# A change to a kernel

A Trainium2 kernel in raw Bass. Each change is traced through the code before it is run; then its result is given, and at the end why.

## The inputs

From the reference program:

~~~python
D_MODEL = 1024
BATCH = 1
SEQ = 1024
DEPTH = 2
HEAD_DIM = 64
POOL_WIDTH = D_MODEL // 4
POOL_WINDOWS = (2, 4, 8, 16)
N_POOL_GROUPS = len(POOL_WINDOWS)
POOL_GC = POOL_WIDTH // N_POOL_GROUPS
ATTN_WIDTH = D_MODEL - POOL_WIDTH
N_ATTN_HEADS = ATTN_WIDTH // HEAD_DIM
DIL_PATTERNS = ((128, 1), (512, 4), (2048, 16))
HEADS_PER_PATTERN = N_ATTN_HEADS // len(DIL_PATTERNS)
ROT_DIM = HEAD_DIM // 4
ROPE_THETA = 500000.0
BLK = 128
D_FF = 4 * D_MODEL
PLE_DIM = 256
EPS = 1e-6
DEPTH_2 = 1
ATT_HEAD_DIM = 64
D_ATT = D_MODEL // 2
N_ATT_HEADS = D_ATT // ATT_HEAD_DIM
D_CONV = D_MODEL // 2
N_CONV_GROUPS = 8
CONV_WIDTH = 31
Q_BLOCK = 128
LN_EPS = 1e-5
GATE_INIT_STD = 0.02
DEEPNORM_ALPHA = (2 * DEPTH_2) ** 0.25
DEEPNORM_BETA = (8 * DEPTH_2) ** -0.25
IN_WIDTHS = (D_ATT, D_ATT, D_ATT, D_ATT, D_CONV, D_CONV, D_CONV, D_MODEL, D_MODEL)
D_IN = sum(IN_WIDTHS)
_first_inputs = second_inputs
_narrow_inputs = second_inputs
_drawn_inputs = setup_inputs
def setup_inputs(seed=0):
    out = dict(first_inputs(seed))
    for name, value in second_inputs(seed + 1).items():
        if name != "x":
            out[name + "_2"] = value
    return out
def setup_inputs(seed=0):
    import zlib
    import numpy as np
    out = dict(_drawn_inputs(seed))
    spreads = {}
    factors = {'norm1': 4.762,
     'pool_scale': 5.034,
     'norm3': 200.0,
     'norm2': 8.0,
     'p': 4.289,
     'w_gate': 6.149,
     'w_ple': 4.282}
    for name, (base, spread) in spreads.items():
        noise = np.random.default_rng([zlib.crc32(name.encode()), seed]).standard_normal(out[name].shape)
        drawn = base * np.exp(spread * noise) if base else spread * noise
        out[name] = __import__('jax').numpy.asarray(drawn.astype(out[name].dtype))
    for name, factor in factors.items():
        out[name] = (out[name] * factor).astype(out[name].dtype)
    return out
~~~

## The kernel

This version passes the check below. Parts that the changes do not touch are left out, as marked.

~~~python
import math
import numpy as np
import concourse.bass as bass
from concourse import mybir
F32 = mybir.dt.float32
F32R = mybir.dt.float32r
I32 = mybir.dt.int32
ALU = mybir.AluOpType
ACT = mybir.ActivationFunctionType
P = 128
KC = 8
S = 1024
HALF = 512
ROUND = 12582912.0
TWO_PI = 2.0 * math.pi
PI_A = 6.28125
PI_B = float(np.float32(np.round((TWO_PI - PI_A) * 2 ** 20) / 2 ** 20))
PI_C = float(np.float32(TWO_PI - PI_A - PI_B))
BIG = 1.0e30
W_IN, W_OUT, FFN, GATE = 0, 20, 28, 92
PANELS = 108
BLOCKS = 4
HN1, CAT, HN2, HID, HN3, PLE = 0, 8, 16, 24, 56, 64
SOURCES = 66
COMBINE = 14
ROTARY_STEPS, FFN_STEPS = 24, 8
STEPS = ROTARY_STEPS + BLOCKS * FFN_STEPS
TABLE_SIN, TABLE_COS = 9, 11
UNITS = 32
GROUPS = 3
GLU, QKV, Z_ATT, G_ATT, Z_CONV, G_CONV, W_OUT2, PANELS2 = 0, 8, 20, 24, 40, 44, 60, 68
XN, ATT, CONV, MERGED = 0, 8, 12, 16
TAPS = 31
LN_MEAN1 = 3
LN_CENTRED1 = LN_MEAN1 + 2
LN_VAR1 = LN_MEAN1 + 5 + 4
LN_SCALED1 = LN_VAR1 + 2
SMALL = 9
CAP = 40.0
TILES = [(hd, half, kb, max(0, kb * P - half * HALF)) for hd in range(8) for half in range(2)
         for kb in range(4 * half + 3, -1, -1)]
DIAGONAL = [kb // 4 == half for _, half, kb, _ in TILES]
FIRST = [kb == 4 * half + 3 for _, half, kb, _ in TILES]
LAST = [kb == 0 for _, _, kb, _ in TILES]
GROUP = [2 * hd + half for hd, half, _, _ in TILES]
def in_pattern(x, g):
    if g == 1:
        return x.rearrange("p (n i r) -> p r n i", n=2, i=128, r=4)
    if g == 2:
        return x.rearrange("p (i r) -> p r i", i=64, r=16)
    return x
def like_pattern(x, g):
    if g == 1:
        return x.rearrange("p (r n i) -> p r n i", r=4, n=2, i=128)
    if g == 2:
        return x.rearrange("p (r i) -> p r i", r=16, i=64)
    return x
def has_prev(g, j):
    return (g == 0 and j > 0) or (g == 1 and j % 2 == 1)
def two_blocks(nc, x, p, positions, norm1, w_in, pool_w, pool_scale, w_out, norm2, w_up, w_down,
# ... lines 61 to 63 left out
    DEPTH = norm1.shape[0]
    X = KC
    N1, S1 = X + DEPTH * PANELS, DEPTH * SOURCES + KC
    L1 = DEPTH * 3
    D = x.shape[2]
    SCALE = 64 ** -0.5
    ALPHA = 2 ** 0.25
    assert DEPTH == 2
    cursor = [-(-nc.sbuf_base // 64) * 64]
    def place(name, shape, dt=F32, at=None):
        size = 4 * int(np.prod(shape[1:]))
        offset = cursor[0] if at is None else at
        if at is None:
            cursor[0] += -(-size // 32) * 32
        return nc.alloc_sbuf_tensor_at(name, shape, dt, offset=offset)
    TILE = 4 * S
# ... lines 80 to 82 left out
    P_hi = place("P_hi", [P, KC, S], F32R)
    P_lo = place("P_lo", [P, KC, S], F32R)
# ... lines 85 to 93 left out
    tmp = place("tmp", [P, S])
# ... lines 95 to 97 left out
    ident = place("ident", [P, P])
# ... lines 99 to 103 left out
    pool_bd = place("pool_bd", [P, 2, P])
    gains = place("gains", [P, 3, KC])
    pool_gain = place("pool_gain", [P, 2])
# ... lines 107 to 120 left out
    qk = place("qk", [P, 4, S], at=at_Q)
    v_tok = place("v_tok", [P, 2, 8, P], at=at_Q + 4 * TILE)
# ... lines 123 to 129 left out
    x_raw = place("x_raw", [P, 8, D], at=at_Q + 6 * TILE)
# ... lines 131 to 158 left out
    stat_sum = place("stat_sum", [P, S], at=at_rope)
    spare = place("spare", [P, S], at=at_rope + TILE)
    ring = [nc.alloc_psum_tensor(f"ring{i}", [P, S], F32) for i in range(2)]
    aux = [nc.alloc_psum_tensor(f"aux{i}", [P, S], F32) for i in range(2)]
    sem = nc.alloc_semaphore
    x_loaded = sem("x_loaded")
    const_loaded = sem("const_loaded")
    small_loaded = sem("small_loaded")
    gains_loaded = sem("gains_loaded")
# ... lines 168 to 170 left out
    consts_made = sem("consts_made")
# ... lines 172 to 174 left out
    panel_done = sem("panel_done")
# ... lines 176 to 178 left out
    scored = sem("scored")
    probs_turned = sem("probs_turned")
    attended = sem("attended")
# ... lines 182 to 192 left out
    source_ready = sem("source_ready")
    cleared = sem("cleared")
    masked = sem("masked")
    max_ready = sem("max_ready")
    probs_taken = sem("probs_taken")
# ... lines 198 to 205 left out
    v_taken = sem("v_taken")
    exped = sem("exped")
    attn_taken = sem("attn_taken")
# ... lines 209 to 251 left out
    x_d = x.rearrange("o (t q) d -> (o q) t d", q=P)
    pool_w_d = pool_w.rearrange("l (c e) i o -> l c e i o", e=2)
# ... lines 254 to 258 left out
    def _(sp):
        sp.dma_start(pos_int[:], positions.partition_broadcast(P).rearrange("p o s -> p (o s)")).then_inc(const_loaded, 16)
        sp.dma_start(rate[:], rates).then_inc(const_loaded, 16)
        sp.dma_start(final_gain[:], final_norm.rearrange("(k q) -> q k", q=P)).then_inc(const_loaded, 16)
        sp.dma_start(gains[:, 0], norm1[0].rearrange("(k q) -> q k", q=P)).then_inc(gains_loaded, 16)
        for t in range(8):
            sp.dma_start(x_raw[:, t], x_d[:, t]).then_inc(x_loaded, 16)
        small_loads = [(bias2[:], b_in_2[0].rearrange("(k q) -> q k", q=P)),
                       (conv_par[:, 0], conv_b_2[0].rearrange("(k q) -> q k", q=P)),
                       (conv_par[:, 1], conv_ln_g_2[0].rearrange("(k q) -> q k", q=P)),
# ... lines 269 to 271 left out
        assert len(small_loads) == SMALL
        def panel(n, slot, src, kc=KC):
            sp.wait_ge(w_ready, (n - X) * 2 + 1)
            sp.dma_start(w_raw[:, slot, 0:kc], src).then_inc(raw_loaded[slot], 16)
        with sp.Fori(0, DEPTH) as l:
            N0 = X + l * PANELS
            sp.wait_ge(source_ready, l * SOURCES + KC)
            for i, norm in enumerate((norm1[DEPTH - 1], norm2[l], norm3[l])):
                sp.dma_start(gains[:, i], norm.rearrange("(k q) -> q k", q=P)).then_inc(gains_loaded, 16)
            sp.dma_start(pool_gain[:], pool_scale[l].rearrange("(k q) -> q k", q=P)).then_inc(gains_loaded, 16)
            sp.wait_ge(consts_made, 1)
            for c in range(2):
                for e in range(2):
                    sp.dma_start(pool_bd[64 * e:64 * e + 64, c, 64 * e:64 * e + 64], pool_w_d[l][c, e]).then_inc(gains_loaded, 16)
            def exchange(f):
                g, i = (f - 2) // 6, (f - 2) % 6
                if f < 2 or i >= 4:
                    return
                if i == 0:
                    sp.wait_ge(slot_free, N0 + f + 1)
                else:
                    sp.wait_ge(rotated, l * 12 + 4 * g + i)
                for lo in (0, 64):
                    sp.dma_start(tmp[lo:lo + 8], qk[lo + 8:lo + 16, i]).then_inc(swapped, 16)
                    sp.dma_start(tmp[lo + 8:lo + 16], qk[lo:lo + 8, i]).then_inc(swapped, 16)
            for f in range(20):
                c = f if f < 2 else 2 + ((f - 2) % 6 // 2) * 6 + (f - 2) // 6 * 2 + f % 2
                panel(N0 + max(f - 1, 0), f % 2, w_in_d[l][:, :, c * P:(c + 1) * P])
                exchange(f - 3)
            for f in range(8):
                panel(N0 + W_OUT + f - 1, f % 2, w_out_d[l][:, :, f * P:(f + 1) * P])
                if f < 3:
                    exchange(W_OUT - 3 + f)
# ... lines 305 to 326 left out
        def panel2(m, src, f, kc=KC):
            panel(N1 + m - 1, m % 2, src[:, :, f * P:(f + 1) * P], kc)
# ... lines 329 to 354 left out
    def _(pool):
        done, base = 0, 0
        def settled():
            nonlocal done
            done += 1
            pool.wait_ge(mix_step, base + done)
# ... lines 361 to 397 left out
        before = done
        one = ones[:, 0:1].rearrange("p (a b) -> p a b", a=1)
        def split(n, used, nth, slot, kc=KC):
            pool.wait_ge(raw_loaded[slot], nth)
            pool.wait_ge(panel_done, used)
            for part in range(2):
                ks = slice(part * kc // 2, (part + 1) * kc // 2)
                g.tensor_tensor(w_hi[:, slot, ks], w_raw[:, slot, ks], one.broadcast_to([P, kc // 2, P]), ALU.mult).then_inc(w_hi_ready, 1)
                pool.wait_ge(w_hi_ready, (n - X) * 2 + part + 1)
                g.tensor_tensor(w_lo[:, slot, ks], w_raw[:, slot, ks], w_hi[:, slot, ks].bitcast(F32), ALU.subtract).then_inc(w_ready, 1)
        MIX = 19
        with pool.Fori(0, DEPTH) as l:
            N0, R0 = X + l * PANELS, l * (PANELS * 8)
            def layer_split(f, b=0, kc=KC):
                split(N0 + b * 16 + f, N0 + b * 16 + max(f - 1, 0), R0 + b * 128 + 16 * (f // 2 + 1), f % 2, kc)
# ... lines 413 to 417 left out
            def window(dst, src, w, part=slice(0, P)):
                g.tensor_tensor(dst[part, 0:w], src[part, 0:w], ones[part, 0:w], ALU.mult).then_inc(mix_step, 1)
                settled()
                g.tensor_tensor(dst[part, w:S], src[part, w:S], src[part, 0:S - w], ALU.add).then_inc(mix_step, 1)
                settled()
# ... lines 423 to 450 left out
        def split2(m, kc=KC):
            split(N1 + m, N1 + m - 1, (N1 - X) * 8 + 16 * (m // 2 + 1), m % 2, kc)
# ... lines 453 to 461 left out
        for s in range(len(TILES) + 3):
            for i, buf, slots, cut in ((s - 1, soft, 4, z_soft_cut), (s - 2, stick, 2, z_weight_cut)):
                if 0 <= i < len(TILES) and DIAGONAL[i]:
                    pool.wait_ge(z_soft if buf is soft else z_weighed, i + 1)
                    o = buf[:, i % slots, TILES[i][3]:TILES[i][3] + P]
                    g.affine_select(out=o, in_=o, compare_op=ALU.is_ge, fill=0.0, base=-1, pattern=[[1, P]], channel_multiplier=-1)\
# ... lines 468 to 471 left out
    def _(pe):
        t = nc.tensor
        pe.wait_ge(consts_made, 2)
        def product(n, slot, src_hi, src_lo, kc, ready):
            for k in range(kc):
                if k == kc // 2:
                    pe.wait_ge(w_ready, (n - X) * 2 + 3)
                pe.wait_ge(source_ready, ready + k + 1)
                for half in range(2):
                    cols = slice(half * HALF, half * HALF + HALF)
                    o = ring[slot][:, cols]
                    t.matmul(o, w_hi[:, slot, k], src_hi[:, k, cols], start=(k == 0), stop=False)
                    t.matmul(o, w_hi[:, slot, k], src_lo[:, k, cols], start=False, stop=False)
                    mm = t.matmul(o, w_lo[:, slot, k], src_hi[:, k, cols], start=False, stop=(k == kc - 1))
            return mm
        def panel(n, used, slot, src_hi, src_lo, ready, kc=KC):
            pe.wait_ge(w_ready, (n - X) * 2 + 2)
            pe.wait_ge(slot_free, used)
            product(n, slot, src_hi, src_lo, kc, ready).then_inc(panel_done, 1)
        def sum_squares(sumsq, n_summed):
            pe.wait_ge(summed, n_summed)
            for half in range(2):
                mm = t.matmul(aux[0][:, half * HALF:half * HALF + HALF], ones[:], sumsq[:, half * HALF:half * HALF + HALF], start=True, stop=True)
            mm.then_inc(stat_done, 1)
        pe.wait_ge(x_loaded, 16 * 8)
        for k in range(KC):
            if k >= 2:
                pe.wait_ge(slot_free, k - 1)
            for b in range(8):
                mm = t.transpose(ring[k % 2][:, b * P:b * P + P], x_raw[:, b, k * P:k * P + P], ident[:])
            mm.then_inc(panel_done, 1)
        pe.wait_ge(slot_free, KC)
        with pe.Fori(0, DEPTH) as l:
            N0, S0 = X + l * PANELS, l * SOURCES
            A0 = l * (GROUPS * UNITS)
            def layer_panel(f, src_hi, src_lo, source, b=0, kc=KC):
                panel(N0 + b * 16 + f, N0 + b * 16 + max(f - 1, 0), f % 2, src_hi, src_lo, S0 + (b * 8 if source == HID else 0) + source, kc)
            def turn_v(g, i):
                pe.wait_ge(slot_free, N0 + 2 + 6 * g + 4 + i + 1)
                if g or i:
                    pe.wait_ge(v_taken, l * 6 + 2 * g + i)
                if g:
                    pe.wait_ge(attn_taken, l * (GROUPS * UNITS // 2) + g * UNITS // 2)
                for j in range(8):
                    mm = t.transpose(aux[0][:, j * P:j * P + P], v_feat[:, i, j * P:j * P + P], ident[:])
                mm.then_inc(v_turned, 1)
            def attention(g):
                A = A0 + g * UNITS
                pe.wait_ge(slot_free, N0 + 2 + 6 * (g + 1))
                pe.wait_ge(rotated, l * 12 + 4 * g + 4)
                pe.wait_ge(v_taken, l * 6 + 2 * g + 2)
                for s in range(UNITS + 3):
                    if s < UNITS:
                        c, j, e = s // 16, s // 2 % 8, s % 2
                        rows_ = slice(64 * e, 64 * e + 64)
                        first = j - 1 if has_prev(g, j) else j
                        if s >= 2:
                            pe.wait_ge(masked, A + s - 1)
                        o = ring[0][:, HALF * (s % 2):HALF * (s % 2) + (j + 1 - first) * P]
                        t.matmul(o, qk[rows_, c, j * P:j * P + P], qk[rows_, 2 + c, first * P:(j + 1) * P],
                                 start=True, stop=True).then_inc(scored, 1)
                    u = s - 2
                    if 0 <= u < UNITS:
                        j = u // 2 % 8
                        pe.wait_ge(exped, A + u + 1)
                        if u >= 2:
                            pe.wait_ge(probs_taken, A + u - 1)
                        for b in range(2 if has_prev(g, j) else 1):
                            mm = t.transpose(ring[1][:, HALF * (u % 2) + b * P:HALF * (u % 2) + b * P + P],
                                             tmp[:, 256 * (u % 2) + b * P:256 * (u % 2) + b * P + P], ident[:])
                        mm.then_inc(probs_turned, 1)
                    u = s - 3
                    if 0 <= u < UNITS:
                        c, j, e = u // 16, u // 2 % 8, u % 2
                        rows_ = slice(64 * e, 64 * e + 64)
                        pe.wait_ge(probs_taken, A + u + 1)
                        pair = u // 2
                        if pair >= 2 and e == 0:
                            pe.wait_ge(attn_taken, l * (GROUPS * UNITS // 2) + g * (UNITS // 2) + pair - 1)
                        o = aux[0][rows_, HALF * (pair % 2):HALF * (pair % 2) + P]
                        blocks = (j - 1, j) if has_prev(g, j) else (j,)
                        for b, jj in enumerate(blocks):
                            mm = t.matmul(o, v_tok[:, c, jj, rows_], tmp[:, HALF + 256 * (u % 2) + b * P:HALF + 256 * (u % 2) + b * P + P],
                                          start=(b == 0), stop=(b == len(blocks) - 1))
                        mm.then_inc(attended, 1)
            sum_squares(sumsq_P, l * 24 + 8)
            for f in range(2):
                layer_panel(f, P_hi, P_lo, HN1)
            for g in range(GROUPS):
                for i in range(6):
                    layer_panel(2 + 6 * g + i, P_hi, P_lo, HN1)
                    if i == 5:
                        turn_v(g, 0)
                turn_v(g, 1)
                attention(g)
            pe.wait_ge(mix_done, l + 1)
            pe.wait_ge(gains_loaded, (l + 1) * (16 * 8) + 16)
            pe.wait_ge(masked, A0 + GROUPS * UNITS)
            pe.wait_ge(probs_taken, A0 + GROUPS * UNITS)
            for c in range(2):
                for half in range(2):
                    cols = slice(half * HALF, half * HALF + HALF)
                    mm = t.matmul(ring[c][:, cols], pool_bd[:, c], pool_u[:, c, cols], start=True, stop=True)
                mm.then_inc(pooled, 1)
            for i, where in enumerate((aux[0], aux[1], ring[0], ring[1], aux[0], aux[1])):
                if i == 0:
                    pe.wait_ge(attn_taken, (l + 1) * (GROUPS * UNITS // 2))
                    pe.wait_ge(exped, A0 + GROUPS * UNITS)
                if i in (2, 3):
# ... lines 581 to 600 left out
            def turn_p(c):
                if c == 0:
                    pe.wait_ge(p_loaded, (l + 1) * 16)
                else:
                    pe.wait_ge(p_taken, l * 2 + 1)
                for b in range(8):
                    mm = t.transpose(aux[0][:, b * P:b * P + P], p_raw[:, b, c * P:c * P + P], ident[:])
                mm.then_inc(p_turned, 1)
# ... lines 609 to 624 left out
        def panel2(m, src_hi, src_lo, source, kc=KC):
            panel(N1 + m, N1 + m - 1, m % 2, src_hi, src_lo, S1 + source, kc)
# ... lines 627 to 629 left out
        def turn_v2(i):
            pe.wait_ge(slot_free, N1 + QKV + 8 + i + 1)
            if i >= 1:
                pe.wait_ge(v2_taken, i)
            for j in range(8):
                mm = t.transpose(aux[0][:, j * P:j * P + P], v2_feat[:, j * P:j * P + P], ident[:])
            mm.then_inc(v2_turned, 1)
# ... lines 637 to 643 left out
        def z_bank(i, col):
            return ring[i % 4 // 2][:, HALF * (i % 2) + col:HALF * (i % 2) + HALF]
# ... lines 646 to 679 left out
        def ln_sum(src, n):
            pe.wait_ge(ln_step, n)
            for half in range(2):
                mm = t.matmul(aux[1][:, half * HALF:half * HALF + HALF], ones[:], src[:, half * HALF:half * HALF + HALF], start=True, stop=True)
            mm.then_inc(ln_summed, 1)
        for f in range(4):
            panel2(Z_ATT + f, P_hi, P_lo, XN)
        for f in range(8):
            panel2(G_ATT + 2 * f, P_hi, P_lo, XN)
            panel2(G_ATT + 2 * f + 1, branch_hi, branch_lo, ATT, 4)
            if f == 5:
                ln_sum(stat_sum, LN_MEAN1)
            if f == 7:
                ln_sum(stat_sum, LN_VAR1)
        for f in range(4):
            panel2(Z_CONV + f, P_hi, P_lo, XN)
        for f in range(8):
            panel2(G_CONV + 2 * f, P_hi, P_lo, XN)
            panel2(G_CONV + 2 * f + 1, branch_hi, branch_lo, CONV, 4)
        def turn_y(f):
            pe.wait_ge(resid_done, f + 1)
            if f >= 1:
                pe.wait_ge(y_taken, f)
            for b in range(8):
                chunk = resid[:, f % 2, b * P:b * P + P]
                t.transpose(aux[0][:, b * P:b * P + P], chunk, ident[:])
                mm = t.matmul(aux[1][:, b:b + 1], chunk, ones[:, 0:1], start=(f == 0 and b == 0), stop=(f == KC - 1), skip_group_check=True)
            mm.then_inc(y_turned, 1)
        for f in range(8):
            panel2(W_OUT2 + f, merged_hi, merged_lo, MERGED)
# ... lines 710 to 713 left out
    def _(act):
# ... lines 715 to 719 left out
        def square(k, read, n_summed):
            act.wait_ge(*read)
            if n_summed is not None:
                act.wait_ge(summed, n_summed)
            a.activation(aux[1][:], h[:, k], ACT.Square).then_inc(squared, 1)
        def root(n_stat, n_rstd):
            act.wait_ge(stat_done, n_stat)
            a.activation(rstd[:], aux[0][:], ACT.Sqrt, scale=1.0 / D, bias=small[:, 0:1]).then_inc(root_done, 1)
        def upper(dst, gain, f):
            a.activation(dst[:, f], h[:, f], ACT.Copy, scale=gain[:, f:f + 1]).then_inc(hi_ready, 1)
        act.wait_ge(gains_loaded, 16)
        for k in range(KC):
            act.wait_ge(panel_done, k + 1)
            a.activation(h[:, k], ring[k % 2][:], ACT.Copy).then_inc(slot_free, 1)
            square(k, (slot_free, k + 1), k or None)
            upper(P_hi, gains[:, 0], k)
        with act.Fori(0, DEPTH) as l:
            N0, S0 = X + l * PANELS, l * SOURCES
            A0 = l * (GROUPS * UNITS)
            act.wait_ge(gains_loaded, (l + 1) * (16 * 8) + 16)
            root(l * 3 + 1, l * 3)
            for g in range(GROUPS):
                for i in range(2):
                    act.wait_ge(v_turned, l * 6 + 2 * g + i + 1)
                    if i == 0 and g > 0:
                        act.wait_ge(attended, A0 + g * UNITS)
                    a.activation(v_tok[:, i].rearrange("p j c -> p (j c)"), aux[0][:], ACT.Copy).then_inc(v_taken, 1)
                A = A0 + g * UNITS
                def take_outputs(pair):
                    c, j = pair // 8, pair % 8
                    act.wait_ge(attended, A + 2 * pair + 2)
                    dst = attn[:, 2 * g + c]
                    if g == 0:
                        dst = dst[:, j * P:j * P + P]
                    elif g == 1:
                        dst = in_pattern(dst, 1)[:, j // 2, j % 2]
                    else:
                        dst = in_pattern(dst, 2)[:, 2 * j:2 * j + 2]
                    src = aux[0][:, HALF * (pair % 2):HALF * (pair % 2) + P]
                    if g == 2:
                        src = src.rearrange("p (r i) -> p r i", r=2)
                    a.activation(dst, src, ACT.Copy).then_inc(attn_taken, 1)
                for u in range(UNITS):
# ... lines 763 to 766 left out
                    a.activation(x_, x_, ACT.Exp, scale=SCALE, bias=neg_max[:, u % 2:u % 2 + 1],
                                 accum_out=row_sum[:, g, j, 2 * c + e:2 * c + e + 1]).then_inc(exped, 1)
                    if u >= 5 and u % 2 == 1:
                        take_outputs((u - 5) // 2)
                take_outputs(14)
                take_outputs(15)
            act.wait_ge(panel_done, N0 + 20)
            for c in range(2):
                act.wait_ge(pooled, l * 2 + c + 1)
                a.activation(P_hi[:, c], ring[c][:], ACT.Copy, scale=pool_gain[:, c:c + 1]).then_inc(hi_ready, 1)
            for i, where in enumerate((aux[0], aux[1], ring[0], ring[1], aux[0], aux[1])):
                act.wait_ge(rows_turned, l * 6 + i + 1)
# ... lines 779 to 794 left out
            def hidden(b, f):
                act.wait_ge(dve_step, l * STEPS + ROTARY_STEPS + b * FFN_STEPS + f + 1)
                act.wait_ge(panel_done, N0 + b * 16 + (FFN + f + 1))
                a.activation(P_hi[:, f], tmp[:], ACT.Copy).then_inc(hi_ready, 1)
# ... lines 799 to 826 left out
        def gate(m, col, func):
            act.wait_ge(slot_free, N1 + m)
            act.wait_ge(panel_done, N1 + m + 1)
            a.activation(tmp[:], ring[m % 2][:], func, bias=bias2[:, col:col + 1]).then_inc(slot_free, 1)
# ... lines 831 to 839 left out
        def z_cols(i):
            return slice(HALF * (i % 2) + TILES[i][3], HALF * (i % 2) + HALF)
# ... lines 842 to 863 left out
        def branch_high(f, source):
            act.wait_ge(branched, (f + 1) if source == ATT else 4 + f + 1)
            a.activation(branch_hi[:, f], (att2 if source == ATT else conv_out)[:, f], ACT.Copy).then_inc(hi_ready, 1)
# ... lines 867 to 869 left out
        def ln_square(k, src, n):
            act.wait_ge(ln_step, n)
            a.activation(aux[1][:], src, ACT.Square).then_inc(ln_squared, 1)
        def ln_deviation(n, width):
            act.wait_ge(ln_summed, n)
            a.activation(rstd[:], aux[1][:], ACT.Sqrt, scale=1.0 / width, bias=small[:, 3:4]).then_inc(ln_root, 1)
        for f in range(8):
            gate(G_ATT + 2 * f, 28 + f, ACT.Sigmoid)
            if f == 7:
                for k in range(4):
                    ln_square(k, conv_out[:, k], LN_CENTRED1 + (3 + k if k else 0))
        ln_deviation(2, 512)
        for k in range(4):
            act.wait_ge(ln_step, LN_SCALED1 + k)
            a.activation(conv_out[:, k], conv_out[:, k], ACT.Silu, scale=conv_par[:, 1, k:k + 1], bias=conv_par[:, 2, k:k + 1]).then_inc(ln_silued, 1)
        for f in range(4):
            gate(Z_CONV + f, 24 + f, ACT.Silu)
            branch_high(f, CONV)
        for f in range(8):
            if f:
# ... lines 890 to 907 left out
    def _(dve):
        v = nc.vector
        at_table = 0
        def table_settled():
            nonlocal at_table
            at_table += 1
            dve.wait_ge(table_step, at_table)
# ... lines 915 to 936 left out
        def add_squares(sumsq, f, n_squared, n_summed):
            dve.wait_ge(squared, n_squared)
            if f == 0:
                v.tensor_copy(sumsq[:], aux[1][:]).then_inc(summed, 1)
            else:
                dve.wait_ge(summed, n_summed)
                v.tensor_tensor(sumsq[:], aux[1][:], sumsq[:], ALU.add).then_inc(summed, 1)
        def lower(hi, lo, gain, n, k):
            dve.wait_ge(hi_ready, n + 1)
            v.scalar_tensor_tensor(lo[:, k], h[:, k], gain[:, k:k + 1], hi[:, k].bitcast(F32), ALU.mult, ALU.subtract)\
                .then_inc(source_ready, 1)
# ... lines 948 to 954 left out
        with dve.Fori(0, DEPTH) as l:
# ... lines 956 to 958 left out
            def invert_rms(n):
                dve.wait_ge(root_done, n)
                v.reciprocal(rstd[:], rstd[:]).then_inc(rstd_ready, 1)
            def low_part(lo, hi, src, source):
                dve.wait_ge(hi_ready, S0 + source + 1)
                v.tensor_tensor(lo, src, hi.bitcast(F32), ALU.subtract).then_inc(source_ready, 1)
            dve.wait_ge(gains_loaded, (l + 1) * (16 * 8) + 16)
            invert_rms(l * 3 + 1)
            for f in range(2):
                dve.wait_ge(rstd_ready, l * 3 + 1)
                dve.wait_ge(panel_done, N0 + f + 1)
                v.tensor_tensor(pool_u[:, f], ring[f][:], rstd[:], ALU.mult).then_inc(slot_free, 1)
            for g in range(GROUPS):
# ... lines 972 to 989 left out
                A = A0 + g * UNITS
                dve.wait_ge(rotated, l * 12 + 4 * g + 4)
                def take_probs(u):
                    n = 2 * P if has_prev(g, u // 2 % 8) else P
                    dve.wait_ge(probs_turned, A + u + 1)
                    if u >= 2:
                        dve.wait_ge(attended, A + u - 1)
                    v.tensor_copy(tmp[:, HALF + 256 * (u % 2):HALF + 256 * (u % 2) + n], ring[1][:, HALF * (u % 2):HALF * (u % 2) + n])\
                        .then_inc(probs_taken, 1)
                for u in range(UNITS):
# ... lines 1000 to 1005 left out
                    else:
                        dve.wait_ge(scored, A + u + 1)
                        v.memset(neg_max[:, u:u + 1], 0.0).then_inc(cleared, 1)
                    v.tensor_tensor_reduce(out=tmp[:, 256 * (u % 2):256 * (u % 2) + n], in0=ring[0][:, HALF * (u % 2):HALF * (u % 2) + n],
                                           in1=m, scale=1.0, scalar=-3.0e38, op0=ALU.add, op1=ALU.max, accum_out=col).then_inc(masked, 1)
                    dve.wait_ge(masked, A + u + 1)
                    v.tensor_scalar(neg_max[:, u % 2:u % 2 + 1], col, -SCALE, None, ALU.mult).then_inc(max_ready, 1)
                take_probs(UNITS - 2)
                take_probs(UNITS - 1)
            dve.wait_ge(panel_done, N0 + 20)
            for c in range(2):
                dve.wait_ge(hi_ready, S0 + CAT + c + 1)
                v.scalar_tensor_tensor(P_lo[:, c], ring[c][:], pool_gain[:, c:c + 1], P_hi[:, c].bitcast(F32), ALU.mult, ALU.subtract)\
                    .then_inc(source_ready, 1)
            C0 = l * COMBINE
            r = [rows[0:4, i] for i in range(6)]
            top = rstd[0:4, :]
            dve.wait_ge(rows_taken, l * 6 + 3)
            v.tensor_tensor(top, r[0], r[1], ALU.max).then_inc(combined, 1)
            dve.wait_ge(combined, C0 + 1)
            v.tensor_tensor(top, top, r[2], ALU.max).then_inc(combined, 1)
# ... lines 1027 to 1048 left out
            def residual(n, f):
                dve.wait_ge(panel_done, n + 1)
                v.tensor_tensor(h[:, f], ring[f % 2][:], h[:, f], ALU.add).then_inc(slot_free, 1)
# ... lines 1052 to 1061 left out
            def up(b, f):
                dve.wait_ge(rstd_ready, l * 3 + 2)
                dve.wait_ge(panel_done, N0 + b * 16 + (FFN + f + 1))
                v.scalar_tensor_tensor(tmp[:], ring[f % 2][:], 0.0, rstd[:], ALU.max, ALU.mult).then_inc(slot_free, 1)
                dve.wait_ge(slot_free, N0 + b * 16 + (FFN + f + 1))
                at = l * STEPS + ROTARY_STEPS + b * FFN_STEPS
                v.tensor_tensor(tmp[:], tmp[:], tmp[:], ALU.mult).then_inc(dve_step, 1)
                dve.wait_ge(dve_step, at + f + 1)
                dve.wait_ge(hi_ready, S0 + b * 8 + (HID + f + 1))
                v.tensor_tensor(P_lo[:, f], tmp[:], P_hi[:, f].bitcast(F32), ALU.subtract).then_inc(source_ready, 1)
                dve.wait_ge(source_ready, S0 + b * 8 + (HID + f + 1))
# ... lines 1073 to 1118 left out
        def low_part2(lo, hi, src, source):
            dve.wait_ge(hi_ready, S1 + source + 1)
            v.tensor_tensor(lo, src, hi.bitcast(F32), ALU.subtract).then_inc(source_ready, 1)
# ... lines 1122 to 1140 left out
        def convolve(n):
            nonlocal taken
            for w, c in todo[taken:taken + n]:
                tap, shift = taps[:, c, w:w + 1], TAPS - 1 - w
                if shift == 0:
                    v.tensor_scalar(conv_out[:, c], conv_in[:, c], tap, conv_par[:, 0, c:c + 1], ALU.mult, ALU.add)\
                        .then_inc(convolved, 1)
                else:
                    dve.wait_ge(convolved, taken - 3)
                    v.scalar_tensor_tensor(conv_out[:, c, shift:], conv_in[:, c, 0:S - shift], tap, conv_out[:, c, shift:], ALU.mult, ALU.add)\
                        .then_inc(convolved, 1)
                taken += 1
        for i in range(12):
            dve.wait_ge(panel_done, N1 + QKV + i + 1)
            if i < 8:
                dst = (q2 if i < 4 else k2)[:, i % 4]
                v.tensor_scalar(dst, ring[i % 2][:], bias2[:, i:i + 1], SCALE if i < 4 else 1.0, ALU.add, ALU.mult).then_inc(slot_free, 1)
            else:
                if i > 8:
                    dve.wait_ge(v2_turned, i - 8)
                v.tensor_scalar(v2_feat[:], ring[i % 2][:], bias2[:, i:i + 1], None, ALU.add).then_inc(slot_free, 1)
            convolve(7)
        dve.wait_ge(slot_free, N1 + Z_ATT)
        def later_before(i):
            return sum(not x for x in LAST[:i])
        for s in range(len(TILES) + 2):
# ... lines 1167 to 1180 left out
            if 0 <= i < len(TILES) and not LAST[i]:
# ... lines 1182 to 1192 left out
                else:
# ... lines 1194 to 1196 left out
                    v.tensor_tensor(new[:, before:], old[:, before:], x_[:, before:], ALU.add).then_inc(z_later, 1)
        def branch(m, f, src, source):
            dve.wait_ge(slot_free, N1 + m + 1)
            v.tensor_tensor(src[:, f], src[:, f], tmp[:], ALU.mult).then_inc(branched, 1)
            dve.wait_ge(branched, (f + 1) if source == ATT else 4 + f + 1)
            low_part2(branch_lo[:, f], branch_hi[:, f], src[:, f], source + f)
        dve.wait_ge(z_taken, 16)
        for f in range(4):
            branch(Z_ATT + f, f, att2, ATT)
            convolve(6)
        at_ln = 0
        def ln_settled(wait=True):
            nonlocal at_ln
            at_ln += 1
            if wait:
                dve.wait_ge(ln_step, at_ln)
        def centre(src, chunks, width, n):
            dve.wait_ge(ln_summed, n)
            v.tensor_scalar(spare[:], aux[1][:], 1.0 / width, None, ALU.mult).then_inc(ln_step, 1)
            ln_settled()
            for k in range(chunks):
                v.tensor_tensor(src[:, k], src[:, k], spare[:], ALU.subtract).then_inc(ln_step, 1)
                ln_settled(k == chunks - 1)
        def add_ln_squares(chunks, first, squares):
            for k in range(chunks):
                dve.wait_ge(ln_squared, squares + k + 1)
                if k == 0:
                    v.tensor_copy(stat_sum[:], aux[1][:]).then_inc(ln_step, 1)
                    ln_settled()
                else:
                    v.tensor_tensor(stat_sum[:], aux[1][:], stat_sum[:], ALU.add).then_inc(ln_step, 1)
                    ln_settled()
        for f in range(8):
            m = G_ATT + 2 * f
            dve.wait_ge(slot_free, N1 + m + 1)
            dve.wait_ge(panel_done, N1 + m + 2)
            v.tensor_tensor(merged[:, f], ring[1][:], tmp[:], ALU.mult).then_inc(slot_free, 1)
            if f < 4:
                convolve(4)
            if f == 4:
                assert taken == len(todo)
                dve.wait_ge(convolved, taken)
                v.tensor_tensor(stat_sum[:], conv_out[:, 0], conv_out[:, 1], ALU.add).then_inc(ln_step, 1)
                ln_settled()
                for k in (2, 3):
                    v.tensor_tensor(stat_sum[:], stat_sum[:], conv_out[:, k], ALU.add).then_inc(ln_step, 1)
                    ln_settled()
                assert at_ln == LN_MEAN1
# ... lines 1245 to 1249 left out
        def invert_deviation(n):
            dve.wait_ge(ln_root, n)
            v.reciprocal(rstd[:], rstd[:]).then_inc(ln_step, 1)
            ln_settled()
# ... lines 1254 to 1292 left out
_INS = ["x", "p", "positions", "norm1", "w_in", "pool_w", "pool_scale", "w_out", "norm2", "w_up", "w_down", "norm3",
        "w_gate", "w_ple", "final_norm", "w_in_2", "b_in_2", "conv_w_2", "conv_b_2", "conv_ln_g_2", "conv_ln_b_2",
        "w_att_proj_2", "w_conv_proj_2", "b_conv_proj_2", "w_out_2", "ln_g_2", "ln_b_2"]
def rotary_rates():
    rot, half = 16, 8
    inv = np.float32(500000.0) ** (-np.arange(0, rot, 2, dtype=np.float32) / np.float32(rot))
    r = np.zeros((2, 64), np.float32)
    r[:, 0:half], r[:, half:rot] = -inv, inv
    return r.reshape(P, 1)
def kernel(**inputs):
# ... lines 1303 to 1306 left out
    for name in _INS:
        a = np.ascontiguousarray(inputs[name])
        arrays[f"in_{name}"] = a
        args.append(nc.dram_tensor(f"in_{name}", a.shape, mybir.dt.from_np(a.dtype), kind="ExternalInput").ap())
    arrays["rates"] = rotary_rates()
    args.append(nc.dram_tensor("rates", (P, 1), F32, kind="ExternalInput").ap())
    out = nc.dram_tensor("out", (1, S, P * KC), F32, kind="ExternalOutput").ap()
# ... lines 1314 to 1317 left out
~~~

## The check

Each version is built for the chip and then run in the instruction-level simulator with its race detector on. The run must end, and the outputs must be finite and agree with the reference within bounds. A version can fail by a data race, a semaphore race, a deadlock, NaN or inf, wrong values, a read of memory that it has not written, or a refusal by the build. The simulator fills memory that was never written with NaN and refuses most reads of bytes that still belong to an earlier tile.

## Change 1, to the kernel above

~~~diff
--- before.py
+++ after.py
@@ -161,7 +161,7 @@
     ring = [nc.alloc_psum_tensor(f"ring{i}", [P, S], F32) for i in range(2)]
     aux = [nc.alloc_psum_tensor(f"aux{i}", [P, S], F32) for i in range(2)]
     sem = nc.alloc_semaphore
-    x_loaded = sem("x_loaded")
+    x_loaded = [sem(f"x_loaded{k}") for k in range(KC)]
     const_loaded = sem("const_loaded")
     small_loaded = sem("small_loaded")
     gains_loaded = sem("gains_loaded")
@@ -261,8 +261,8 @@
         sp.dma_start(rate[:], rates).then_inc(const_loaded, 16)
         sp.dma_start(final_gain[:], final_norm.rearrange("(k q) -> q k", q=P)).then_inc(const_loaded, 16)
         sp.dma_start(gains[:, 0], norm1[0].rearrange("(k q) -> q k", q=P)).then_inc(gains_loaded, 16)
-        for t in range(8):
-            sp.dma_start(x_raw[:, t], x_d[:, t]).then_inc(x_loaded, 16)
+        for k in range(KC):
+            sp.dma_start(x_raw[:, :, k * P:k * P + P], x_d[:, :, k * P:k * P + P]).then_inc(x_loaded[k], 16)
         small_loads = [(bias2[:], b_in_2[0].rearrange("(k q) -> q k", q=P)),
                        (conv_par[:, 0], conv_b_2[0].rearrange("(k q) -> q k", q=P)),
                        (conv_par[:, 1], conv_ln_g_2[0].rearrange("(k q) -> q k", q=P)),
@@ -275,14 +275,6 @@
             sp.dma_start(w_raw[:, slot, 0:kc], src).then_inc(raw_loaded[slot], 16)
         with sp.Fori(0, DEPTH) as l:
             N0 = X + l * PANELS
-            sp.wait_ge(source_ready, l * SOURCES + KC)
-            for i, norm in enumerate((norm1[DEPTH - 1], norm2[l], norm3[l])):
-                sp.dma_start(gains[:, i], norm.rearrange("(k q) -> q k", q=P)).then_inc(gains_loaded, 16)
-            sp.dma_start(pool_gain[:], pool_scale[l].rearrange("(k q) -> q k", q=P)).then_inc(gains_loaded, 16)
-            sp.wait_ge(consts_made, 1)
-            for c in range(2):
-                for e in range(2):
-                    sp.dma_start(pool_bd[64 * e:64 * e + 64, c, 64 * e:64 * e + 64], pool_w_d[l][c, e]).then_inc(gains_loaded, 16)
             def exchange(f):
                 g, i = (f - 2) // 6, (f - 2) % 6
                 if f < 2 or i >= 4:
@@ -298,6 +290,15 @@
                 c = f if f < 2 else 2 + ((f - 2) % 6 // 2) * 6 + (f - 2) // 6 * 2 + f % 2
                 panel(N0 + max(f - 1, 0), f % 2, w_in_d[l][:, :, c * P:(c + 1) * P])
                 exchange(f - 3)
+                if f == 2:
+                    sp.wait_ge(source_ready, l * SOURCES + KC)
+                    for i, norm in enumerate((norm1[DEPTH - 1], norm2[l], norm3[l])):
+                        sp.dma_start(gains[:, i], norm.rearrange("(k q) -> q k", q=P)).then_inc(gains_loaded, 16)
+                    sp.dma_start(pool_gain[:], pool_scale[l].rearrange("(k q) -> q k", q=P)).then_inc(gains_loaded, 16)
+                    sp.wait_ge(consts_made, 1)
+                    for c in range(2):
+                        for e in range(2):
+                            sp.dma_start(pool_bd[64 * e:64 * e + 64, c, 64 * e:64 * e + 64], pool_w_d[l][c, e]).then_inc(gains_loaded, 16)
             for f in range(8):
                 panel(N0 + W_OUT + f - 1, f % 2, w_out_d[l][:, :, f * P:(f + 1) * P])
                 if f < 3:
@@ -472,7 +473,7 @@
     def _(pe):
         t = nc.tensor
         pe.wait_ge(consts_made, 2)
-        def product(n, slot, src_hi, src_lo, kc, ready):
+        def product(n, slot, src_hi, src_lo, kc, ready, between=None):
             for k in range(kc):
                 if k == kc // 2:
                     pe.wait_ge(w_ready, (n - X) * 2 + 3)
@@ -483,18 +484,20 @@
                     t.matmul(o, w_hi[:, slot, k], src_hi[:, k, cols], start=(k == 0), stop=False)
                     t.matmul(o, w_hi[:, slot, k], src_lo[:, k, cols], start=False, stop=False)
                     mm = t.matmul(o, w_lo[:, slot, k], src_hi[:, k, cols], start=False, stop=(k == kc - 1))
+                if between is not None and k < 3:
+                    between(k)
             return mm
-        def panel(n, used, slot, src_hi, src_lo, ready, kc=KC):
+        def panel(n, used, slot, src_hi, src_lo, ready, kc=KC, between=None):
             pe.wait_ge(w_ready, (n - X) * 2 + 2)
             pe.wait_ge(slot_free, used)
-            product(n, slot, src_hi, src_lo, kc, ready).then_inc(panel_done, 1)
+            product(n, slot, src_hi, src_lo, kc, ready, between).then_inc(panel_done, 1)
         def sum_squares(sumsq, n_summed):
             pe.wait_ge(summed, n_summed)
             for half in range(2):
                 mm = t.matmul(aux[0][:, half * HALF:half * HALF + HALF], ones[:], sumsq[:, half * HALF:half * HALF + HALF], start=True, stop=True)
             mm.then_inc(stat_done, 1)
-        pe.wait_ge(x_loaded, 16 * 8)
         for k in range(KC):
+            pe.wait_ge(x_loaded[k], 16)
             if k >= 2:
                 pe.wait_ge(slot_free, k - 1)
             for b in range(8):
@@ -504,8 +507,9 @@
         with pe.Fori(0, DEPTH) as l:
             N0, S0 = X + l * PANELS, l * SOURCES
             A0 = l * (GROUPS * UNITS)
-            def layer_panel(f, src_hi, src_lo, source, b=0, kc=KC):
-                panel(N0 + b * 16 + f, N0 + b * 16 + max(f - 1, 0), f % 2, src_hi, src_lo, S0 + (b * 8 if source == HID else 0) + source, kc)
+            def layer_panel(f, src_hi, src_lo, source, b=0, kc=KC, between=None):
+                panel(N0 + b * 16 + f, N0 + b * 16 + max(f - 1, 0), f % 2, src_hi, src_lo,
+                      S0 + (b * 8 if source == HID else 0) + source, kc, between)
             def turn_v(g, i):
                 pe.wait_ge(slot_free, N0 + 2 + 6 * g + 4 + i + 1)
                 if g or i:
@@ -515,55 +519,64 @@
                 for j in range(8):
                     mm = t.transpose(aux[0][:, j * P:j * P + P], v_feat[:, i, j * P:j * P + P], ident[:])
                 mm.then_inc(v_turned, 1)
+            def attention_step(g, s):
+                A = A0 + g * UNITS
+                if s < UNITS:
+                    c, j, e = s // 16, s // 2 % 8, s % 2
+                    rows_ = slice(64 * e, 64 * e + 64)
+                    first = j - 1 if has_prev(g, j) else j
+                    if s >= 2:
+                        pe.wait_ge(masked, A + s - 1)
+                    o = ring[0][:, HALF * (s % 2):HALF * (s % 2) + (j + 1 - first) * P]
+                    t.matmul(o, qk[rows_, c, j * P:j * P + P], qk[rows_, 2 + c, first * P:(j + 1) * P],
+                             start=True, stop=True).then_inc(scored, 1)
+                u = s - 2
+                if 0 <= u < UNITS:
+                    j = u // 2 % 8
+                    pe.wait_ge(exped, A + u + 1)
+                    if u >= 2:
+                        pe.wait_ge(probs_taken, A + u - 1)
+                    for b in range(2 if has_prev(g, j) else 1):
+                        mm = t.transpose(ring[1][:, HALF * (u % 2) + b * P:HALF * (u % 2) + b * P + P],
+                                         tmp[:, 256 * (u % 2) + b * P:256 * (u % 2) + b * P + P], ident[:])
+                    mm.then_inc(probs_turned, 1)
+                u = s - 3
+                if 0 <= u < UNITS:
+                    c, j, e = u // 16, u // 2 % 8, u % 2
+                    rows_ = slice(64 * e, 64 * e + 64)
+                    pe.wait_ge(probs_taken, A + u + 1)
+                    pair = u // 2
+                    if pair >= 2 and e == 0:
+                        pe.wait_ge(attn_taken, l * (GROUPS * UNITS // 2) + g * (UNITS // 2) + pair - 1)
+                    o = aux[0][rows_, HALF * (pair % 2):HALF * (pair % 2) + P]
+                    blocks = (j - 1, j) if has_prev(g, j) else (j,)
+                    for b, jj in enumerate(blocks):
+                        mm = t.matmul(o, v_tok[:, c, jj, rows_], tmp[:, HALF + 256 * (u % 2) + b * P:HALF + 256 * (u % 2) + b * P + P],
+                                      start=(b == 0), stop=(b == len(blocks) - 1))
+                    mm.then_inc(attended, 1)
             def attention(g):
-                A = A0 + g * UNITS
                 pe.wait_ge(slot_free, N0 + 2 + 6 * (g + 1))
                 pe.wait_ge(rotated, l * 12 + 4 * g + 4)
-                pe.wait_ge(v_taken, l * 6 + 2 * g + 2)
-                for s in range(UNITS + 3):
-                    if s < UNITS:
-                        c, j, e = s // 16, s // 2 % 8, s % 2
-                        rows_ = slice(64 * e, 64 * e + 64)
-                        first = j - 1 if has_prev(g, j) else j
-                        if s >= 2:
-                            pe.wait_ge(masked, A + s - 1)
-                        o = ring[0][:, HALF * (s % 2):HALF * (s % 2) + (j + 1 - first) * P]
-                        t.matmul(o, qk[rows_, c, j * P:j * P + P], qk[rows_, 2 + c, first * P:(j + 1) * P],
-                                 start=True, stop=True).then_inc(scored, 1)
-                    u = s - 2
-                    if 0 <= u < UNITS:
-                        j = u // 2 % 8
-                        pe.wait_ge(exped, A + u + 1)
-                        if u >= 2:
-                            pe.wait_ge(probs_taken, A + u - 1)
-                        for b in range(2 if has_prev(g, j) else 1):
-                            mm = t.transpose(ring[1][:, HALF * (u % 2) + b * P:HALF * (u % 2) + b * P + P],
-                                             tmp[:, 256 * (u % 2) + b * P:256 * (u % 2) + b * P + P], ident[:])
-                        mm.then_inc(probs_turned, 1)
-                    u = s - 3
-                    if 0 <= u < UNITS:
-                        c, j, e = u // 16, u // 2 % 8, u % 2
-                        rows_ = slice(64 * e, 64 * e + 64)
-                        pe.wait_ge(probs_taken, A + u + 1)
-                        pair = u // 2
-                        if pair >= 2 and e == 0:
-                            pe.wait_ge(attn_taken, l * (GROUPS * UNITS // 2) + g * (UNITS // 2) + pair - 1)
-                        o = aux[0][rows_, HALF * (pair % 2):HALF * (pair % 2) + P]
-                        blocks = (j - 1, j) if has_prev(g, j) else (j,)
-                        for b, jj in enumerate(blocks):
-                            mm = t.matmul(o, v_tok[:, c, jj, rows_], tmp[:, HALF + 256 * (u % 2) + b * P:HALF + 256 * (u % 2) + b * P + P],
-                                          start=(b == 0), stop=(b == len(blocks) - 1))
-                        mm.then_inc(attended, 1)
+                for s in range(UNITS):
+                    if s == 3:
+                        pe.wait_ge(v_taken, l * 6 + 2 * g + 2)
+                    attention_step(g, s)
             sum_squares(sumsq_P, l * 24 + 8)
             for f in range(2):
                 layer_panel(f, P_hi, P_lo, HN1)
             for g in range(GROUPS):
                 for i in range(6):
-                    layer_panel(2 + 6 * g + i, P_hi, P_lo, HN1)
+                    if i == 0 and g > 0:
+                        pe.wait_ge(masked, A0 + g * UNITS)
+                        layer_panel(2 + 6 * g, P_hi, P_lo, HN1, between=lambda k: attention_step(g - 1, UNITS + k))
+                    else:
+                        layer_panel(2 + 6 * g + i, P_hi, P_lo, HN1)
                     if i == 5:
                         turn_v(g, 0)
                 turn_v(g, 1)
                 attention(g)
+            for s in range(UNITS, UNITS + 3):
+                attention_step(GROUPS - 1, s)
             pe.wait_ge(mix_done, l + 1)
             pe.wait_ge(gains_loaded, (l + 1) * (16 * 8) + 16)
             pe.wait_ge(masked, A0 + GROUPS * UNITS)
@@ -689,10 +702,10 @@
             panel2(G_ATT + 2 * f + 1, branch_hi, branch_lo, ATT, 4)
             if f == 5:
                 ln_sum(stat_sum, LN_MEAN1)
-            if f == 7:
-                ln_sum(stat_sum, LN_VAR1)
         for f in range(4):
             panel2(Z_CONV + f, P_hi, P_lo, XN)
+            if f == 0:
+                ln_sum(stat_sum, LN_VAR1)
         for f in range(8):
             panel2(G_CONV + 2 * f, P_hi, P_lo, XN)
             panel2(G_CONV + 2 * f + 1, branch_hi, branch_lo, CONV, 4)
@@ -736,7 +749,6 @@
         with act.Fori(0, DEPTH) as l:
             N0, S0 = X + l * PANELS, l * SOURCES
             A0 = l * (GROUPS * UNITS)
-            act.wait_ge(gains_loaded, (l + 1) * (16 * 8) + 16)
             root(l * 3 + 1, l * 3)
             for g in range(GROUPS):
                 for i in range(2):
@@ -770,6 +782,7 @@
                         take_outputs((u - 5) // 2)
                 take_outputs(14)
                 take_outputs(15)
+            act.wait_ge(gains_loaded, (l + 1) * (16 * 8) + 16)
             act.wait_ge(panel_done, N0 + 20)
             for c in range(2):
                 act.wait_ge(pooled, l * 2 + c + 1)
@@ -878,12 +891,14 @@
             if f == 7:
                 for k in range(4):
                     ln_square(k, conv_out[:, k], LN_CENTRED1 + (3 + k if k else 0))
+        gate(Z_CONV, 24, ACT.Silu)
         ln_deviation(2, 512)
         for k in range(4):
             act.wait_ge(ln_step, LN_SCALED1 + k)
             a.activation(conv_out[:, k], conv_out[:, k], ACT.Silu, scale=conv_par[:, 1, k:k + 1], bias=conv_par[:, 2, k:k + 1]).then_inc(ln_silued, 1)
         for f in range(4):
-            gate(Z_CONV + f, 24 + f, ACT.Silu)
+            if f >= 1:
+                gate(Z_CONV + f, 24 + f, ACT.Silu)
             branch_high(f, CONV)
         for f in range(8):
             if f:
@@ -962,7 +977,6 @@
             def low_part(lo, hi, src, source):
                 dve.wait_ge(hi_ready, S0 + source + 1)
                 v.tensor_tensor(lo, src, hi.bitcast(F32), ALU.subtract).then_inc(source_ready, 1)
-            dve.wait_ge(gains_loaded, (l + 1) * (16 * 8) + 16)
             invert_rms(l * 3 + 1)
             for f in range(2):
                 dve.wait_ge(rstd_ready, l * 3 + 1)
@@ -1012,6 +1026,7 @@
                     v.tensor_scalar(neg_max[:, u % 2:u % 2 + 1], col, -SCALE, None, ALU.mult).then_inc(max_ready, 1)
                 take_probs(UNITS - 2)
                 take_probs(UNITS - 1)
+            dve.wait_ge(gains_loaded, (l + 1) * (16 * 8) + 16)
             dve.wait_ge(panel_done, N0 + 20)
             for c in range(2):
                 dve.wait_ge(hi_ready, S0 + CAT + c + 1)
@@ -1159,7 +1174,8 @@
                 if i > 8:
                     dve.wait_ge(v2_turned, i - 8)
                 v.tensor_scalar(v2_feat[:], ring[i % 2][:], bias2[:, i:i + 1], None, ALU.add).then_inc(slot_free, 1)
-            convolve(7)
+            if i < 11:
+                convolve(7)
         dve.wait_ge(slot_free, N1 + Z_ATT)
         def later_before(i):
             return sum(not x for x in LAST[:i])
@@ -1203,7 +1219,7 @@
         dve.wait_ge(z_taken, 16)
         for f in range(4):
             branch(Z_ATT + f, f, att2, ATT)
-            convolve(6)
+            convolve(7)
         at_ln = 0
         def ln_settled(wait=True):
             nonlocal at_ln
@@ -1232,7 +1248,7 @@
             dve.wait_ge(panel_done, N1 + m + 2)
             v.tensor_tensor(merged[:, f], ring[1][:], tmp[:], ALU.mult).then_inc(slot_free, 1)
             if f < 4:
-                convolve(4)
+                convolve(5 if f < 3 else 4)
             if f == 4:
                 assert taken == len(todo)
                 dve.wait_ge(convolved, taken)
~~~

### Trace

1. Hunks in order.
   - `x_loaded` becomes eight semaphores. The x DMAs are cut by column chunk, not by token block.
   - SP: the `gains`, `pool_gain` and `pool_bd` loads, with their waits on `source_ready` and `consts_made`, move behind the DMA of panel f=2.
   - PE `product`/`panel`/`layer_panel` gain a `between` callback, run after k=0,1,2.
   - PE waits for `x_loaded[k]` per chunk.
   - PE `attention` is split: steps 0..31 stay, and steps 32..34 run inside the next group's first panel, or after the loop for the last group. The `v_taken` wait moves to s=3. A `masked` wait is added.
   - PE: the second `ln_sum` moves behind panel Z_CONV (`aux[1]`).
   - ACT and DVE: the `gains_loaded` wait moves behind attention. `gate(Z_CONV)` moves ahead of `ln_deviation(2)` (`tmp`, `ring[0]`).
   - DVE: convolve quotas change.

2. x load. `x_raw` is [P,8,D]. The destination `x_raw[:, :, k*P:k*P+P]` is partition, 8, 128, and `x_d` has the same order. Transposes at k read `x_raw[:, b, k*P:k*P+P]` for b=0..7, exactly what DMA k writes. One DMA feeds each semaphore, so 16 is its full count, which the Trainium skill gives as "all landed". By k=7 all eight have been waited for. Seven more semaphores are small against the 256 on the core, of which some are reserved.

3. Could the SP move deadlock? SP f=0 and f=1 wait for `w_ready` >= (N0-X)*2+1. PE's threshold of +2 for the first half of panel n shows `w_ready` carries one earlier increment, so +1 means every panel before n is split. At f=2, n=N0+1, so the split of N0 must finish. That needs `raw_loaded[0]` (issued at f=0) and `panel_done` >= N0, which for l=0 is the eight transposes. ACT there needs `gains_loaded` 16, issued before the loop. No later SP DMA is needed. For l=1, `source_ready` >= 74 needs only layer 0's tail, whose DMAs were issued earlier, and PE's `sum_squares` at the head of layer 1.

4. Are the gains still right? `gains[:, 0]` is overwritten after `source_ready` 8, after every `upper` and `lower` of norm1[0]. The next printed readers of `pool_gain` are behind `gains_loaded` >= 144 on both ACT and DVE, and PE keeps its own wait before reading `pool_bd`. Total: 16 + 3*16 + 16 + 4*16 = 144 = 128+16. Layer 1 issues after `source_ready` 74, past layer 0's waits, so its increments cannot satisfy them.

5. What did the removed ACT and DVE waits also carry? They brought `consts_made` >= 1 and `source_ready` 8. ACT `root` reads `small` and writes `rstd`. It waits for `stat_done`, which PE increments after `consts_made` 2 and `summed` 8. DVE waits for `root_done`, so it inherits both. In layer 0 the last `upper` and the last `lower` may still be running when `root` starts, and they touch `h`, `gains`, P_hi and P_lo. Whether a left-out table step uses `rstd` after the sums cannot be seen (partly left out: kernel).

6. Could panels f=0,1 land in `w_raw` too soon, now that they precede the `source_ready` wait? Slot reuse is covered by `w_ready`, as in step 3: at l=1 f=1, all splits through N0-1 are finished. Its placement is left out, so an alias is not judged.

7. Attention steps, group 0 into panel f=8 (slot 0, `ring[0]`).
   - Before it, `pe.wait_ge(masked, A0 + 32)` ensures that DVE has read scores 30 and 31 out of `ring[0]`.
   - k=0: s=32 transposes u=30 into `ring[1]` bank 0 after `probs_taken` 29, and multiplies u=29 into `aux[0]`.
   - k=1: s=33 transposes u=31 into bank 1 and multiplies u=30, waiting for `attn_taken` 14.
   - k=2: s=34 multiplies u=31 after `probs_taken` 32.
   - The open product group is in `ring[0]`'s two banks and the others are elsewhere, so no `first_mm` clears another group's bits. `mm` is local in each function, so `panel_done` still rides on the product's last matmul.

8. Can the new `masked` 32 wait hang? DVE must finish mask 31 first. After its loop it takes units 30 and 31, so inside the loop it takes at most 29, which needs `probs_turned` 30 (s=31, issued) and `attended` 28 (s=30, issued). Later steps are not needed. `attn_taken` 14 comes from ACT at u=31, `take_outputs(13)`, which waits for `attended` 28. It is reachable.

9. Does panel f=9 overwrite `ring[1]` while DVE reads probabilities? Its `used` is only N0+8. But PE passed `probs_taken` 32 at s=34 inside panel 8, so unit 31 has left `ring[1]`.

10. `tmp` is reused by SP's `exchange(8)`. It waits for `slot_free` N0+9, an evacuation that needs panel 8 done. PE completes matmuls in program order, and steps 32..34 precede that panel's last matmul, so all PE reads of `tmp` are over. DVE writes `qk` after the same `panel_done`, and steps s >= 32 issue no score matmul. `v_tok` is rewritten by ACT only after `attended` A0+32.

11. `aux[0]` for the next group: `turn_v(1,0)` waits for `attn_taken` 16, all outputs taken. With `v_taken` moved to s=3, steps 0..2 touch only `ring[0]`, `ring[1]`, `qk`, `tmp` and `ident`, and u=0 is the first writer of `aux[0]` and reader of `v_tok`, behind that wait. The last group's three steps run before `pool_bd`, whose block waits for `masked` and `probs_taken` 96. In layer 1, A0=96 and the `attn_taken` base is 48, both consistent.

12. LN reordering. ACT `gate(Z_CONV)` waits for `slot_free` N1+40, given by DVE's last `merged` product, and `panel_done` N1+41. PE panel 40 needs `slot_free` N1+39 and no LN step. PE then issues `ln_sum` after `ln_step` LN_VAR1=12, and ACT's four squares precede the gate, so 12 is reachable. Then come `ln_summed` 2, `ln_deviation`, and DVE's reciprocal. `invert_deviation` is defined after the `merged` loop, so DVE cannot block on it before releasing slot 40. PE panel 41 needs only N1+40. No cycle.

13. Does the early gate lose `tmp`? Its reader is DVE's CONV branch 0. The next printed writer is `gate(Z_CONV + 1)`, after `branch_high(0)`, which waits for `branched` 5. DVE's printed LN helpers use `spare`, `stat_sum` and `rstd`; the scaling lines are left out.

14. Convolution: 4*31 = 124. New quotas: 11*7 + 4*7 + 5*3 + 4 = 77+28+15+4 = 124. `assert taken == len(todo)` holds, the same ordered list is walked, and `convolved >= taken-3` is unaffected. The final use stays at f=3, so lifetimes do not lengthen.

15. Weighing: no fault is found. The riskiest new access is panel 8's write of `ring[0]` followed by panel 9's write of `ring[1]`, closed by the added `masked` wait and by `probs_taken` A+32 in step 34. The residual doubt is aliasing in left-out lines, for the earlier `w_raw` DMA and for `root`. The version is forecast to pass.

Verdict before the run: it passes the check (chance of passing: 85 in 100).

### Result

The version passed the check.

## Why change 1 passed

A near version failed with a semaphore race:

~~~text
SemaphoreRace: PE (I-3491) waits for semaphore $100 x_loaded >= 16, which can be met by SP (I-128) (incremented it to 16) and also by SP (I-135) (incremented it to 128): on hardware the wait may pass after either.
~~~

From that version to this one:

~~~diff
--- before.py
+++ after.py
@@ -162,5 +162,5 @@
     aux = [nc.alloc_psum_tensor(f"aux{i}", [P, S], F32) for i in range(2)]
     sem = nc.alloc_semaphore
-    x_loaded = sem("x_loaded")
+    x_loaded = [sem(f"x_loaded{k}") for k in range(KC)]
     const_loaded = sem("const_loaded")
     small_loaded = sem("small_loaded")
@@ -263,5 +263,5 @@
         sp.dma_start(gains[:, 0], norm1[0].rearrange("(k q) -> q k", q=P)).then_inc(gains_loaded, 16)
         for k in range(KC):
-            sp.dma_start(x_raw[:, :, k * P:k * P + P], x_d[:, :, k * P:k * P + P]).then_inc(x_loaded, 16)
+            sp.dma_start(x_raw[:, :, k * P:k * P + P], x_d[:, :, k * P:k * P + P]).then_inc(x_loaded[k], 16)
         small_loads = [(bias2[:], b_in_2[0].rearrange("(k q) -> q k", q=P)),
                        (conv_par[:, 0], conv_b_2[0].rearrange("(k q) -> q k", q=P)),
@@ -498,5 +498,5 @@
             mm.then_inc(stat_done, 1)
         for k in range(KC):
-            pe.wait_ge(x_loaded, 16 * (k + 1))
+            pe.wait_ge(x_loaded[k], 16)
             if k >= 2:
                 pe.wait_ge(slot_free, k - 1)
~~~

The easiest place to break was the start of the x transposes. The old code issued eight DMAs on one semaphore and waited once for `16 * 8`, the sum of all of them, so completion order did not matter. The change lets PE start on chunk k while later DMAs are still in flight.

The near version kept one `x_loaded` and waited for `16 * (k + 1)`. Its message says the wait for 16 can be met by SP (I-128), which brought the count to 16, and also by SP (I-135), which brought it to 128. These are likely the DMAs of k=0 and k=7.

The rule comes from both the message and the Trainium skill's page on DMA. A DMA's engines finish independently, so on a semaphore shared by DMAs in flight together a later DMA's partial increments can fill an earlier threshold, and completion is not FIFO per issuing engine. A transpose could then read `x_raw` columns that have not landed. Only the last threshold, 128, needs every increment.

In the passing version `then_inc(x_loaded[k], 16)` is the only increment of that semaphore. `pe.wait_ge(x_loaded[k], 16)` therefore means all of DMA k, which writes exactly the columns `k * P:k * P + P` that transpose k reads.

The deferred attention steps rest on separate lines: the added `masked` wait, and the `probs_taken` wait in step 34. The chip itself was not run.

The trace in hindsight. The forecast was right. Step 2 decided the point that the near version shows: one DMA per semaphore, with 16 as its full count, and matching column slices. It did not spell out that a shared count with partial thresholds would race, and step 15 ranked the `ring` reuse as riskier.

Step 12 is false in "PE panel 41 needs only N1+40". That is its `slot_free` value. It also waits on `w_ready` and `source_ready`, and stands behind the moved `ln_sum`, which waits for `ln_step` 12. Likewise "no LN step" for panel 40 holds only for its own waits: in PE's order it stands behind the first `ln_sum`, which waits for `ln_step` 3. The absence of a cycle survives.

The recounts 144, 124, 12 and the step 8 values hold. Steps 5, 6, 8, 10, 12 and 13 lean in part on left-out lines. The pass settles their doubts for the simulator only.

To carry over. When one wait for the total of several DMAs is split into waits for each piece, check that DMAs in flight together that are waited for separately do not share a semaphore, and that what the waiting instruction reads lies in the slices waited for. Partial thresholds on a semaphore shared by DMAs in flight together do not identify which DMA landed.
